# Conditioned transformer block: forget-gated attention, convolution mixing and convolutional feed-forward

A Trainium2 kernel in Tile, and a series of changes to it. Each change is traced through the code, then its result is given.

The first phase computes the conditioning vectors, normalizes and transposes `x`, and projects values, keys, queries and a gated convolution with split high and low operands, parking results in DRAM tiles. The attention phase runs 72 steps over 64 units of one head and two row tiles; within a step the generators `turn`, `scores`, `weights` and `values` work on different units, while `store` generators in `slow` write `m_at`. The last phase mixes `m_at`, `m_hi` and `m_lo` through `w_out` in `mixed`, then applies the feed-forward network in groups of column pairs. Matmuls accumulate in PSUM banks, the vector and scalar engines evacuate them, these two and the GPSIMD engine split the results, and DMAs move data to and from DRAM. Tracked data dependencies order readers after writers, pools limit the live tiles per tag, and `K` constrains the order of the instructions passed to it.

## The inputs

The reference program's inputs, by name, type and shape:

~~~text
x: float32 [1, 2048, 1024]
c: float32 [1, 1024]
w_ada: float32 [1, 1024, 6144]
b_ada: float32 [1, 6144]
norm1_g: float32 [1, 1024]
w_in: float32 [1, 1024, 3080]
b_forget: float32 [1, 8]
q_norm_g: float32 [1, 64]
k_norm_g: float32 [1, 64]
conv_mix_w: float32 [1, 3, 512]
w_out: float32 [1, 1024, 1024]
norm2_g: float32 [1, 1024]
w_up: float32 [1, 1024, 5632]
ffn_conv_w: float32 [1, 3, 5632]
w_down: float32 [1, 2816, 1024]
~~~

## The kernel

This version passes the check below.

~~~python
from contextlib import ExitStack
import concourse.bass as bass
import concourse.tile as tile
from concourse import mybir
from concourse.masks import make_identity
from concourse._compat import with_exitstack
F32 = mybir.dt.float32
F32R = mybir.dt.float32r
F16 = mybir.dt.float16
BF16 = mybir.dt.bfloat16
I32 = mybir.dt.int32
AF = mybir.ActivationFunctionType
ALU = mybir.AluOpType
AX = mybir.AxisListType
PSUM = bass.MemoryType.PSUM
DRAM = bass.MemoryType.DRAM
P = 128
S = 2048
D = 1024
H = 8
DH = 64
AW = 512
CD = 512
DFF = 2816
NT = S // P
KD = D // P
NPAIR = DFF // P
EPS = 1e-6
NEG = -1.0e38
LN_PS = 9.704060527839234
WU = (NT + 1) * P
WB = 6
LEAD = 2
MID = 7
GROUPS = ((0, 8), (8, 15), (15, 22))
@with_exitstack
def kernel_body(
    ctx: ExitStack,
    tc: tile.TileContext,
    x: bass.AP,
    c: bass.AP,
    w_ada: bass.AP,
    b_ada: bass.AP,
    norm1_g: bass.AP,
    w_in: bass.AP,
    b_forget: bass.AP,
    q_norm_g: bass.AP,
    k_norm_g: bass.AP,
    conv_mix_w: bass.AP,
    w_out: bass.AP,
    norm2_g: bass.AP,
    w_up: bass.AP,
    ffn_conv_w: bass.AP,
    w_down: bass.AP,
    out: bass.AP,
):
    nc = tc.nc
    V, A, G, T = nc.vector, nc.scalar, nc.gpsimd, nc.tensor
    x, c, out = x[0], c[0:1], out[0]
    w_ada, b_ada, w_in, w_out, w_up, w_down = w_ada[0], b_ada[0:1], w_in[0], w_out[0], w_up[0], w_down[0]
    b_forget, ffn_conv_w, conv_mix_w = b_forget[0:1], ffn_conv_w[0], conv_mix_w[0]
    const = ctx.enter_context(tc.tile_pool(name="const", bufs=1))
    dram = ctx.enter_context(tc.tile_pool(name="dram", bufs=1, space=DRAM))
    q_hi = dram.tile([P, 4, S], F32, name="q_hi")
    q_lo = dram.tile([P, 4, S], F32, name="q_lo")
    k_hi = dram.tile([P, 4, S], F32, name="k_hi")
    k_lo = dram.tile([P, 4, S], F32, name="k_lo")
    v_sc = dram.tile([S, AW], F32, name="v_sc")
    v16_sc = dram.tile([4, S, 2, P], F16, name="v16_sc")
    nf_sc = dram.tile([H, S], F32, name="nf_sc")
    m_at = [dram.tile([P, S], F32, name=f"m_at{i}") for i in range(4)]
    m_hi = [dram.tile([P, S], F32, name=f"m_hi{i}") for i in range(4)]
    m_lo = [dram.tile([P, S], F32, name=f"m_lo{i}") for i in range(4)]
    ident = const.tile([P, P], F32, name="ident")
    make_identity(nc, ident)
    ident_b = const.tile([P, P], BF16, name="ident_b")
    V.tensor_copy(ident_b, ident)
    ones = const.tile([P, P], F32, name="ones")
    V.memset(ones, 1.0)
    maskb = const.tile([P, P], BF16, name="maskb")
    V.memset(maskb, 0.0)
    G.affine_select(out=maskb, in_=maskb, pattern=[[-1, P]], compare_op=ALU.is_ge, fill=NEG, base=0, channel_multiplier=1)
    cst = const.tile([P, P], F32, name="cst")
    g2n = const.tile([P, KD], F32, name="g2n")
    fcw = const.tile([P, 132], F32, name="fcw")
    a1 = const.tile([P, KD], F32, name="a1")
    sh1 = const.tile([P, KD], F32, name="sh1")
    a2 = const.tile([P, KD], F32, name="a2")
    sh2 = const.tile([P, KD], F32, name="sh2")
    cact = const.tile([P, KD], F32, name="cact")
    gq = const.tile([P, 2], F32, name="gq")
    gates = const.tile([P, 2 * D], F32, name="gates")
    halo = const.tile([P, 2 * NPAIR, 2], F32, name="halo")
    G.memset(halo, 0.0)
    bf_b = const.tile([P, H], F32, name="bf_b")
    fg = const.tile([P, H, NT], F32, name="fg")
    vmax = const.tile([P, NT], F32, name="vmax")
    vs = const.tile([P, 1], F32, name="vs")
    vi = const.tile([P, 1], F32, name="vi")
    def rsqrt_steps(pool, v, n, tag):
        b = pool.tile([P, n], I32, tag=tag + "b", name=tag + "b")
        y = pool.tile([P, n], F32, tag=tag + "y", name=tag + "y")
        t = pool.tile([P, n], F32, tag=tag + "t", name=tag + "t")
        yield V.tensor_scalar(b, v.bitcast(I32), 1, None, op0=ALU.logical_shift_right)
        yield V.tensor_scalar(y.bitcast(I32), b, -1.0, 1597463007.0, op0=ALU.mult, op1=ALU.add)
        yield V.tensor_scalar(v, v, -0.5, None, op0=ALU.mult)
        for it in range(3):
            yield V.tensor_tensor(t, y, y, op=ALU.mult)
            yield V.tensor_tensor(t, t, v, op=ALU.mult)
            yield V.scalar_tensor_tensor(v if it == 2 else y, t, 1.5, y, op0=ALU.add, op1=ALU.mult)
    def rsqrt(*args):
        for _ in rsqrt_steps(*args):
            pass
    def pool_copy(dst, src):
        G.tensor_scalar(dst, src, 1.0, 0.0, op0=ALU.mult, op1=ALU.add)
    K = tc.keep_in_program_order
    def mm3(acc, ah, al, bh, bl, first, last, pin=True):
        for a, b, st, sp in ((ah, bh, first, False), (ah, bl, False, False), (al, bh, False, last)):
            ins = T.matmul(acc, lhsT=a, rhs=b, start=st, stop=sp)
            if pin:
                K(ins)
    st = ExitStack()
    end = ctx.enter_context(ExitStack())
    with ExitStack() as ph:
        hap = tc.tile_pool(name="ha", bufs=1, side="right")
        ha = hap.__enter__()
        wpool = ph.enter_context(tc.tile_pool(name="wpool", bufs=8))
        ps_t = ph.enter_context(tc.tile_pool(name="ps_t", bufs=2, space=PSUM))
        ps_m = ph.enter_context(tc.tile_pool(name="ps_m", bufs=6, space=PSUM))
        h_hi = [[None] * 4 for _ in range(KD)]
        h_lo = [[None] * 4 for _ in range(KD)]
        def alloc_h(pool, chunks):
            for k in range(KD):
                for i in chunks:
                    h_hi[k][i] = pool.tile([P, 512], F32R, name=f"hh{k}_{i}")
                    h_lo[k][i] = pool.tile([P, 512], F32R, name=f"hl{k}_{i}")
        alloc_h(ha, (0, 1))
        def w_slice(src, shape):
            raw = wpool.tile(shape, F32, tag="wr", name="wr", bufs=4)
            nc.sync.dma_start(raw, src)
            return w_split(raw, shape)
        def w_split(raw, shape, eng=V):
            hi = wpool.tile(shape, F32R, tag="wh", name="wh")
            lo = wpool.tile(shape, F32R, tag="wl", name="wl")
            A.activation(hi, raw, AF.Copy)
            eng.tensor_tensor(lo, raw, hi.bitcast(F32), op=ALU.subtract)
            return hi, lo
        with ExitStack() as pa:
            ap = pa.enter_context(tc.tile_pool(name="ap", bufs=1, side="right"))
            wap = tc.tile_pool(name="wap", bufs=4)
            wap_pool = wap.__enter__()
            sm = ap.tile([P, P], F32, name="sm")
            sm2 = ap.tile([P, P], F32, name="sm2")
            sm3 = ap.tile([P, P], F32, name="sm3")
            V.memset(sm, 0.0)
            V.memset(sm3, 0.0)
            rows = lambda v: v.rearrange("a (r k) -> (a r) k", k=P)
            nc.sync.dma_start(sm[64:72, :], rows(c))
            nc.sync.dma_start(sm[0:48, :], rows(b_ada))
            nc.sync.dma_start(sm[48:56, :], rows(norm1_g))
            x_t = []
            def load_x(ch):
                for i in range(4 * ch, 4 * ch + 4):
                    x_t.append((wap_pool if ch == 1 else ap).tile([P, D], F32, tag="x", name="x_t", bufs=4))
                    nc.sync.dma_start(x_t[i], x[i * P : (i + 1) * P, :])
            load_x(0)
            pt = ps_t.tile([P, 512], F32, tag="tr", name="pt")
            T.transpose(pt[:, 0:P], sm, ident)
            V.tensor_copy(cst[:, 0:72], pt[:, 0:72])
            cc = cst[:, 64:72]
            ce = ap.tile([P, KD], F32, name="ce")
            A.activation(ce, cc, AF.Exp, scale=-1.0)
            V.tensor_scalar(ce, ce, 1.0, None, op0=ALU.add)
            V.reciprocal(ce, ce)
            V.tensor_tensor(cact, cc, ce, op=ALU.mult)
            bg = ap.tile([P, KD], F32, name="bg")
            V.scalar_tensor_tensor(bg, cst[:, KD : 2 * KD], 1.0, cst[:, 48:56], op0=ALU.add, op1=ALU.mult)
            wv = []
            def modulation(j, other=()):
                other = iter(other)
                pmod = ps_t.tile([P, 512], F32, tag="tr", name="pmod")
                wa = wap_pool.tile([P, KD, 2 * P], F32, tag="wa", name="wa")
                for s in range(2):
                    nc.sync.dma_start(
                        wa[:, :, s * P : (s + 1) * P],
                        w_ada[:, s * D + j * P : s * D + (j + 1) * P].rearrange("(k p) n -> p k n", p=P),
                    )
                raw = wap_pool.tile([P, AW + H], F32, tag="wvr", name="wvr", bufs=4)
                nc.sync.dma_start(raw, w_in[j * P : (j + 1) * P, 2 * AW : 3 * AW + H])
                acc = [wap_pool.tile([P, 2 * P], F32, tag=f"mo{e}", name="acc", bufs=2) for e in range(2)]
                for k in range(KD):
                    a = acc[k % 2]
                    if k < 2:
                        K(V.tensor_scalar(a, wa[:, k, :], cact[:, k : k + 1], None, op0=ALU.mult))
                    else:
                        K(V.scalar_tensor_tensor(a, wa[:, k, :], cact[:, k : k + 1], a, op0=ALU.mult, op1=ALU.add))
                    for _ in range(2):
                        for ins in other:
                            K(ins)
                            break
                for ins in other:
                    K(ins)
                for s in range(2):
                    for e in range(2):
                        K(T.matmul(
                            pmod[:, s : s + 1], lhsT=acc[e][:, s * P : (s + 1) * P], rhs=ones[:, 0:1],
                            start=(e == 0), stop=(e == 1),
                        ))
                K(A.activation(sh1[:, j : j + 1], pmod[:, 0:1], AF.Identity, bias=cst[:, j : j + 1]))
                K(A.activation(
                    a1[:, j : j + 1], pmod[:, 1:2], AF.Identity,
                    bias=bg[:, j : j + 1], scale=cst[:, 48 + j : 49 + j],
                ))
                wv.append(w_split(raw, [P, AW + H], V if j % 2 else G))
            def normalize(ch):
                ss = ap.tile([P, 4], F32, tag="ss", name="ss", bufs=2)
                for t in range(4):
                    i = ch * 4 + t
                    junk = ap.tile([P, D], BF16, tag="junk", name="junk")
                    K(A.activation(junk, x_t[i], AF.Square, accum_out=ss[:, t : t + 1]))
                yield V.tensor_scalar(ss, ss, 1.0 / D, EPS, op0=ALU.mult, op1=ALU.add)
                yield from rsqrt_steps(ap, ss, 4, "r")
                for t in range(4):
                    i = ch * 4 + t
                    if ch < 1 and t % 2:
                        G.tensor_scalar(x_t[i], x_t[i], ss[:, t : t + 1], 0.0, op0=ALU.mult, op1=ALU.add)
                    else:
                        K(V.tensor_scalar(x_t[i], x_t[i], ss[:, t : t + 1], None, op0=ALU.mult))
            def transpose_in(ch, k):
                pt = ps_t.tile([P, 512], F32, tag="tr", name="pt")
                for t in range(4):
                    K(T.transpose(pt[:, t * P : (t + 1) * P], x_t[ch * 4 + t][:, k * P : (k + 1) * P], ident))
                hf32 = ap.tile([P, 512], F32, tag="hf", name="hf32", bufs=2)
                K(A.activation(hf32, pt, AF.Identity, bias=sh1[:, k : k + 1], scale=a1[:, k : k + 1]))
                pool_copy(h_hi[k][ch], hf32)
                rest = lambda: K((V if ch else G).tensor_tensor(h_lo[k][ch], hf32, h_hi[k][ch].bitcast(F32), op=ALU.subtract))
                if ch:
                    rest()
                return rest
            def value_products(pv, ch, t, k):
                ah, al = h_hi[k][ch][:, t * P : (t + 1) * P], h_lo[k][ch][:, t * P : (t + 1) * P]
                for n in range(2):
                    bh, bl = wv[k][0][:, n * 260 : (n + 1) * 260], wv[k][1][:, n * 260 : (n + 1) * 260]
                    mm3(pv[n][:, 0:260], ah, al, bh, bl, k == 0, k == KD - 1)
            def pin(norms):
                for ins in norms:
                    K(ins)
            early = [[ps_m.tile([P, 512], F32, tag="mm", name="pv") for _ in range(2)] for _ in range(3)]
            for k in range(KD + 2):
                if k < KD:
                    modulation(k, () if k else normalize(0))
                if 0 < k <= KD:
                    rest()
                if k < KD:
                    rest = transpose_in(0, k)
                if k == KD - 1:
                    load_x(1)
                    load_x(2)
                    norms = normalize(1)
                    next(norms)
                if k >= 2:
                    for t in range(3):
                        value_products(early[t], 0, t, k - 2)
            pin(norms)
            nc.sync.dma_start(bf_b, b_forget[0].partition_broadcast(P))
            nc.sync.dma_start(sm3[56:64, :], rows(norm2_g))
            nc.sync.dma_start(sm3[72:84, :], rows(conv_mix_w))
            for i, g in enumerate((q_norm_g, k_norm_g)):
                for j in range(2):
                    nc.sync.dma_start(sm3[84 + i : 85 + i, j * DH : (j + 1) * DH], g)
            fr = rows(ffn_conv_w)
            nc.sync.dma_start(sm2, fr[0:P, :])
            nc.sync.dma_start(sm3[86:90, :], fr[P:132, :])
            for ch in range(4):
                if ch == 1:
                    wap.__exit__(None, None, None)
                    alloc_h(ph.enter_context(tc.tile_pool(name="hb", bufs=1)), (2, 3))
                if ch == 2:
                    load_x(3)
                    for g, col in ((0, 2 * D), (1, 5 * D)):
                        nc.sync.dma_start(gates[:, g * D : (g + 1) * D], b_ada[0, col : col + D].partition_broadcast(P))
                for t in range(4):
                    i = ch * 4 + t
                    if (ch, t) == (2, 1):
                        pin(normalize(3))
                    if i < 3:
                        pv = early[i]
                    else:
                        pv = [ps_m.tile([P, 512], F32, tag="mm", name="pv") for _ in range(2)]
                        for k in range(KD):
                            value_products(pv, ch, t, k)
                            first = {3: 1, 6: 2, 11: 3}
                            if i in first and k >= 4:
                                transpose_in(first[i], k - 4)
                            elif i - 1 in first and k < 4:
                                transpose_in(first[i - 1], k + 4)
                            elif (i, k) == (4, 4):
                                pin(normalize(2))
                    if ch:
                        vt = ap.tile([P, AW], F32, tag="vt", name="vt", bufs=1)
                    else:
                        vt = wap_pool.tile([P, AW], F32, tag="wvr", name="vt", bufs=4)
                    K(A.activation(vt[:, 0:260], pv[0][:, 0:260], AF.Copy))
                    K(A.activation(vt[:, 260:AW], pv[1][:, 0:252], AF.Copy))
                    K(V.tensor_tensor(fg[:, :, i], pv[1][:, 252:260], bf_b, op=ALU.add))
                    K(V.tensor_reduce(vmax[:, i : i + 1], vt, axis=AX.X, op=ALU.max, apply_absolute_value=True))
                    nc.scalar.dma_start(v_sc[i * P : (i + 1) * P, :], vt)
            pt = ps_t.tile([P, 512], F32, tag="tr", name="pt")
            T.transpose(pt[:, 0:P], sm3, ident)
            T.transpose(pt[:, P : 2 * P], sm2, ident)
            V.tensor_copy(cst[:, 72:90], pt[:, 72:90])
            V.tensor_copy(g2n, pt[:, 56:64])
            V.tensor_copy(fcw[:, 0:P], pt[:, P : 2 * P])
            V.tensor_copy(fcw[:, P:132], pt[:, 86:90])
            V.tensor_scalar(gq[:, 0:1], cst[:, 84:85], 0.125, None, op0=ALU.mult)
            V.tensor_copy(gq[:, 1:2], cst[:, 85:86])
        bp = ph.enter_context(tc.tile_pool(name="bp", bufs=2))
        n = [P, P]
        f2 = fg.rearrange("p h t -> p (h t)")
        e_ = bp.tile(n, F32, name="e_", bufs=1)
        s_ = bp.tile(n, F32, name="s_", bufs=1)
        p_ = bp.tile(n, F32, name="p_", bufs=1)
        V.tensor_scalar(e_, f2, -1.0, None, op0=ALU.mult)
        V.tensor_tensor(e_, e_, f2, op=ALU.max)
        A.activation(e_, e_, AF.Exp, scale=-1.0)
        V.tensor_scalar(s_, e_, 2.0, None, op0=ALU.add)
        V.reciprocal(s_, s_)
        V.tensor_tensor(s_, s_, e_, op=ALU.mult)
        V.tensor_tensor(e_, s_, s_, op=ALU.mult)
        V.tensor_scalar(p_, e_, 1.0 / 17, None, op0=ALU.mult)
        for m in range(7, 0, -1):
            V.scalar_tensor_tensor(p_, p_, 1.0 / (2 * m + 1), e_, op0=ALU.add, op1=ALU.mult)
        V.scalar_tensor_tensor(p_, p_, 1.0, s_, op0=ALU.add, op1=ALU.mult)
        V.tensor_scalar(e_, f2, 0.0, None, op0=ALU.min)
        V.scalar_tensor_tensor(p_, p_, -2.0, e_, op0=ALU.mult, op1=ALU.add)
        tri = bp.tile(n, F32, name="tri", bufs=1)
        G.affine_select(out=tri, in_=ones, pattern=[[1, P]], compare_op=ALU.is_ge, fill=0.0, base=0, channel_multiplier=-1)
        blk = bp.tile([P, H, NT], F32, name="blk", bufs=1)
        G.affine_select(
            out=blk, in_=ones.rearrange("p (h t) -> p h t", h=H), pattern=[[-NT, H], [0, NT]],
            compare_op=ALU.is_ge, fill=0.0, base=0, channel_multiplier=1,
        )
        G.affine_select(
            out=blk, in_=blk, pattern=[[NT, H], [1, NT]], compare_op=ALU.is_gt, fill=0.0, base=0, channel_multiplier=-1,
        )
        G.affine_select(
            out=blk, in_=blk, pattern=[[NT, H], [0, NT]], compare_op=ALU.is_ge, fill=0.0, base=NT - 1,
            channel_multiplier=-1,
        )
        cum = bp.tile(n, F32, name="cum", bufs=1)
        def running_sum():
            pc = ps_t.tile([P, 512], F32, tag="tr", name="pc")
            K(T.matmul(pc[:, 0:P], lhsT=p_, rhs=tri, start=True, stop=True))
            V.tensor_copy(cum, pc[:, 0:P])
        def running_offset():
            po = ps_t.tile([P, 512], F32, tag="tr", name="po")
            K(T.matmul(po[:, 0:1], lhsT=blk.rearrange("p h t -> p (h t)"), rhs=cum[:, P - 1 : P], start=True, stop=True))
            off = bp.tile([P, 1], F32, name="off", bufs=1)
            V.tensor_copy(off, po[:, 0:1])
            V.tensor_scalar(cum, cum, off, -1.0, op0=ALU.add, op1=ALU.mult)
            nc.scalar.dma_start(nf_sc.rearrange("h (t k) -> (h t) k", k=P), cum)
        vr = bp.tile([1, 1], F32, name="vr", bufs=1)
        def largest_value():
            vm = bp.tile([P, 1], F32, name="vm", bufs=1)
            V.tensor_reduce(vm, vmax, axis=AX.X, op=ALU.max)
            pt = ps_t.tile([P, 512], F32, tag="tr", name="pt")
            K(T.transpose(pt[0:1, 0:P], vm, ident))
            V.tensor_reduce(vr, pt[0:1, 0:P], axis=AX.X, op=ALU.max)
        def value_scale():
            pt = ps_t.tile([P, 512], F32, tag="tr", name="pt")
            K(T.matmul(pt[:, 0:1], lhsT=ones[0:1, :], rhs=vr, start=True, stop=True))
            V.tensor_scalar(vs, pt[:, 0:1], 1.0e-30, None, op0=ALU.max)
            V.tensor_scalar(vs.bitcast(I32), vs.bitcast(I32), 0x7F800000, None, op0=ALU.bitwise_and)
            V.reciprocal(vs, vs)
            V.tensor_scalar(vs.bitcast(I32), vs.bitcast(I32), 0x7F800000, None, op0=ALU.bitwise_and)
            V.tensor_scalar(vs, vs, 16384.0, None, op0=ALU.mult)
            V.reciprocal(vi, vs)
        def value_tile(i):
            vt = bp.tile([P, AW], F32, tag="tf", name="vt")
            nc.sync.dma_start(vt, v_sc[i * P : (i + 1) * P, :])
            def split():
                vo = bp.tile([P, H, P], F16, tag="th", name="vo")
                v3 = vt.rearrange("p (h d) -> p h d", d=DH)
                A.activation(vo[:, :, 0:DH], v3, AF.Copy, scale=vs)
                V.scalar_tensor_tensor(vo[:, :, DH:P], v3, vs, vo[:, :, 0:DH], op0=ALU.mult, op1=ALU.subtract)
                nc.scalar.dma_start(
                    v16_sc[:, i * P : (i + 1) * P, :, :].rearrange("r p a d -> p r a d"),
                    vo.rearrange("p (r a) d -> p r a d", a=2),
                )
            return split
        splits = []
        def value_tiles(i):
            if splits:
                splits.pop()()
            if i < NT:
                splits.append(value_tile(i))
        def project(col, gain, dst_hi, dst_lo, hooks):
            w = [w_slice(w_in[k * P : (k + 1) * P, col : col + AW], [P, AW]) for k in range(KD)]
            def finish(i, qn):
                pt = ps_t.tile([P, 512], F32, tag="tr", name="pt")
                for j in range(4):
                    K(T.transpose(
                        pt[:, j * P : (j + 1) * P], qn[:, 2 * j : 2 * j + 2, :].rearrange("p h d -> p (h d)"), ident
                    ))
                tf = bp.tile([P, 512], F32, tag="tf", name="tf")
                th = bp.tile([P, 512], F32R, tag="th", name="th")
                tl = bp.tile([P, 512], F32R, tag="tl", name="tl")
                A.activation(tf, pt, AF.Copy, scale=gain)
                pool_copy(th, tf)
                V.tensor_tensor(tl, tf, th.bitcast(F32), op=ALU.subtract)
                for dst, src in ((dst_hi, th), (dst_lo, tl)):
                    nc.scalar.dma_start(
                        dst[:, :, i * P : (i + 1) * P], src.bitcast(F32).rearrange("p (j n) -> p j n", j=4)
                    )
            normed = []
            for i in range(NT):
                ch, t = divmod(i, 4)
                acc = ps_m.tile([P, 512], F32, tag="mm", name="acc")
                for k in range(KD):
                    ah, al = h_hi[k][ch][:, t * P : (t + 1) * P], h_lo[k][ch][:, t * P : (t + 1) * P]
                    mm3(acc, ah, al, w[k][0], w[k][1], k == 0, k == KD - 1)
                    if k == MID and len(normed) == 2:
                        finish(*normed.pop(0))
                a3 = acc.rearrange("p (h d) -> p h d", d=DH)
                sq = bp.tile([P, 512], F32, tag="z", name="sq")
                A.activation(sq, acc, AF.Square)
                r = bp.tile([P, H], F32, tag="r", name="r")
                V.tensor_reduce(r, sq.rearrange("p (h d) -> p h d", d=DH), axis=AX.X, op=ALU.add)
                V.tensor_scalar(r, r, 1.0 / DH, EPS, op0=ALU.mult, op1=ALU.add)
                rsqrt(bp, r, H, "rq")
                qn = bp.tile([P, H, DH], F32, tag="qn", name="qn")
                V.tensor_tensor(qn, a3, r.unsqueeze(2).broadcast_to([P, H, DH]), op=ALU.mult)
                normed.append((i, qn))
                if i in hooks:
                    hooks[i]()
                if col == 0:
                    value_tiles(i)
            def finish_last():
                finish(*normed.pop(0))
                if col == 0 and not normed:
                    value_tiles(NT)
            return finish_last
        def modulate(m):
            col, q = ((3, 0), (4, 1), (2, 2), (5, 3))[m // 4][0] * D, m % 4
            acc = bp.tile([P, 256], F32, tag="mo", name="mo", bufs=2)
            for k in range(KD):
                wm = bp.tile([P, 256], F32, tag="wm", name="wm")
                nc.sync.dma_start(wm, w_ada[k * P : (k + 1) * P, col + q * 256 : col + (q + 1) * 256])
                if k == 0:
                    V.tensor_scalar(acc, wm, cact[:, 0:1], None, op0=ALU.mult)
                else:
                    V.scalar_tensor_tensor(acc, wm, cact[:, k : k + 1], acc, op0=ALU.mult, op1=ALU.add)
            def columns():
                pm = ps_t.tile([P, 512], F32, tag="tr", name="pm")
                for u in range(2):
                    K(T.matmul(
                        pm[:, u : u + 1], lhsT=acc[:, u * P : (u + 1) * P], rhs=ones[:, 0:1], start=True, stop=True
                    ))
                j = q * 2
                if col == 3 * D:
                    V.tensor_tensor(sh2[:, j : j + 2], pm[:, 0:2], cst[:, 24 + j : 26 + j], op=ALU.add)
                else:
                    V.scalar_tensor_tensor(
                        a2[:, j : j + 2], pm[:, 0:2], 1.0, cst[:, 32 + j : 34 + j], op0=ALU.add, op1=ALU.add
                    )
                    V.tensor_tensor(a2[:, j : j + 2], a2[:, j : j + 2], g2n[:, j : j + 2], op=ALU.mult)
            def rows():
                o = (0 if col == 2 * D else D) + q * 256
                pm = ps_t.tile([P, 512], F32, tag="tr", name="pm")
                K(T.matmul(pm[:, 0:256], lhsT=ones, rhs=acc, start=True, stop=True))
                V.tensor_tensor(gates[:, o : o + 256], pm[:, 0:256], gates[:, o : o + 256], op=ALU.add)
            return columns if col in (3 * D, 4 * D) else rows
        pieces = []
        def piece():
            if pieces:
                pieces.pop(0)()
            if taken[1] < 16:
                pieces.append(modulate(taken[1]))
                taken[1] += 1
        taken = [0, 0]
        last_k = project(AW, gq[:, 1:2], k_hi, k_lo, {3: running_sum, 5: running_offset, 7: largest_value, 9: value_scale})
        last_q = project(0, gq[:, 0:1], q_hi, q_lo, {0: last_k, 1: last_k, 3: piece, 6: piece, 9: piece, 12: piece, 15: piece})
        def load_head(h):
            pr, r0 = h // 2, (h % 2) * DH
            r1 = r0 + DH
            tiles, loads = [], []
            for tag, srcs in (("kh", (k_hi, k_hi)), ("qs", (q_hi, q_lo)), ("kl", (k_lo,))):
                t = sp.tile([P, S], F32R, tag=tag, name=tag)
                for n, src in enumerate(srcs):
                    loads.append((t.bitcast(F32)[n * DH : (n + 1) * DH, :], src[r0:r1, pr, :]))
                tiles.append(t)
            t = sp.tile([P, S], F32, tag="nf", name="nf")
            loads.append((t, nf_sc[h].partition_broadcast(P)))
            return (*tiles, t), loads
        def issue(load):
            nc.scalar.dma_start(*load)
        for j in range(4):
            w = {}
            for name, col in (("x", 3 * AW + H), ("c", 3 * AW + H + 2 * CD), ("b", 3 * AW + H + CD)):
                w[name] = [
                    w_slice(
                        w_in[hf * 512 : (hf + 1) * 512, col + j * P : col + (j + 1) * P].rearrange("(k p) n -> p k n", p=P),
                        [P, 4, P],
                    )
                    for hf in range(2)
                ]
            zp = None
            for ch in range(4):
                if j == 3 and ch == 2:
                    hap.__exit__(None, None, None)
                    sp = st.enter_context(tc.tile_pool(name="sp", bufs=2, side="right"))
                    head, loads = load_head(0)
                    for ld in loads:
                        issue(ld)
                pr = {}
                for name in ("x", "c", "b"):
                    pr[name] = ps_m.tile([P, 512], F32, tag="mm", name="pr")
                    for k in range(KD):
                        wh, wl = w[name][k // 4]
                        mm3(pr[name], wh[:, k % 4, :], wl[:, k % 4, :], h_hi[k][ch], h_lo[k][ch], k == 0, k == KD - 1)
                        if (j, ch, k) == (0, 0, MID) and name in "xc":
                            last_q()
                z = bp.tile([P, 514], F32, tag="z", name="z")
                if ch == 0:
                    G.memset(z[:, 0:2], 0.0)
                else:
                    G.tensor_copy(z[:, 0:2], zp[:, 512:514])
                A.activation(z[:, 2:514], pr["x"], AF.Copy)
                V.tensor_tensor(z[:, 2:514], z[:, 2:514], pr["c"], op=ALU.mult)
                zp = z
                if j or ch:
                    piece()
                bt = bp.tile([P, 512], F32, tag="qn", name="bt")
                A.activation(bt, pr["b"], AF.Copy)
                y = bp.tile([P, 512], F32, tag="tf", name="y")
                cw = [cst[:, 72 + 4 * m + j : 73 + 4 * m + j] for m in range(3)]
                G.tensor_scalar(y, z[:, 0:512], cw[0], None, op0=ALU.mult)
                V.scalar_tensor_tensor(y, z[:, 1:513], cw[1], y, op0=ALU.mult, op1=ALU.add)
                V.scalar_tensor_tensor(y, z[:, 2:514], cw[2], y, op0=ALU.mult, op1=ALU.add)
                V.tensor_tensor(y, y, bt, op=ALU.mult)
                th = bp.tile([P, 512], F32R, tag="th", name="th")
                tl = bp.tile([P, 512], F32R, tag="tl", name="tl")
                A.activation(th, y, AF.Copy)
                V.tensor_tensor(tl, y, th.bitcast(F32), op=ALU.subtract)
                nc.scalar.dma_start(m_hi[j][:, ch * 512 : (ch + 1) * 512], th.bitcast(F32))
                nc.scalar.dma_start(m_lo[j][:, ch * 512 : (ch + 1) * 512], tl.bitcast(F32))
    with ExitStack() as ph:
        cs = ph.enter_context(tc.tile_pool(name="cs", bufs=6))
        cp = ph.enter_context(tc.tile_pool(name="cp", bufs=2))
        ps_s = st.enter_context(tc.tile_pool(name="ps_s", bufs=4, space=PSUM, side="right"))
        ps_x = ph.enter_context(tc.tile_pool(name="ps_x", bufs=2, space=PSUM))
        ps_o = ph.enter_context(tc.tile_pool(name="ps_o", bufs=2, space=PSUM))
        def load_values(pr):
            v16 = cp.tile([P, NT, 2, P], F16, tag="v16", name="v16")
            nc.scalar.dma_start(v16, v16_sc[pr].rearrange("(t p) a d -> p t a d", p=P))
            return v16
        v16 = [load_values(0)]
        chunks = []
        heads = {0: head}
        for h in range(H):
            for u in range(NT // 2):
                o0 = 0
                for i in (NT - 1 - u, u):
                    w = (i + 1) * P
                    for c0 in range(0, w, 512):
                        chunks.append((h, u, i, o0, c0, min(w - c0, 512), c0 + 512 >= w))
                    o0 += w
        products = []
        def product(g):
            while len(products) < min(g + 1, len(chunks)):
                h, u, i, o0, c0, cw, last = chunks[len(products)]
                kh, qs, kl, nf = heads[h]
                qt = qs[:, i * P : (i + 1) * P]
                ps = ps_s.tile([P, 512], F32, tag="s", name="ps")
                K(T.matmul(ps[:, 0:cw], lhsT=qt, rhs=kh[:, c0 : c0 + cw], start=True, stop=False))
                K(T.matmul(ps[:, 0:cw], lhsT=qt[0:DH, :], rhs=kl[0:DH, c0 : c0 + cw], start=False, stop=not last))
                if last:
                    K(T.matmul(ps[:, cw - P : cw], lhsT=ident_b, rhs=maskb, start=False, stop=True))
                products.append(ps)
        taken[0] = 0
        def scores(un):
            nf = heads[un["h"]][3]
            un["s"] = s_t = cs.tile([P, WU], F32, tag="s", name="s_t", bufs=4)
            un["parts"] = []
            late = None
            while taken[0] < len(chunks) and chunks[taken[0]][:2] == (un["h"], un["u"]):
                _, _, i, o0, c0, cw, last = chunks[taken[0]]
                product(taken[0] + LEAD)
                ps = products[taken[0]]
                products[taken[0]] = None
                taken[0] += 1
                if c0 == 0:
                    mx = cs.tile([P, 4], F32, tag="mx", name="mx")
                g = c0 // 512
                K(V.tensor_tensor_reduce(
                    out=s_t[:, o0 + c0 : o0 + c0 + cw], in0=ps[:, 0:cw], in1=nf[:, c0 : c0 + cw], scale=1.0,
                    scalar=-3.0e38 if g == 0 else mx[:, g - 1 : g],
                    op0=ALU.add, op1=ALU.max, accum_out=mx[:, g : g + 1],
                ))
                if late:
                    K(V.tensor_scalar(*late, -1.0, LN_PS, op0=ALU.mult, op1=ALU.add))
                    late = None
                if last:
                    nb = cs.tile([P, 1], F32, tag="nb", name="nb")
                    late = (nb, mx[:, g : g + 1])
                    l = cs.tile([P, 1], F32, tag="l", name="l", bufs=12)
                    un["parts"].append((i, i + 1, o0 // P, l, nb))
                yield
            K(V.tensor_scalar(*late, -1.0, LN_PS, op0=ALU.mult, op1=ALU.add))
        def weights(un):
            s_t = un["s"]
            for _, n, b0, l, nb in un["parts"]:
                cols = s_t[:, b0 * P : (b0 + n) * P]
                K(A.activation(cols, cols, AF.Exp, bias=nb, accum_out=l))
                yield
        def turn(un):
            s_t = un["s"]
            near = cp.tile([P, 2, WB, P], F16, tag="near", name="near", bufs=3)
            far = cp.tile([P, 2, NT + 1 - WB, P], F16, tag="far", name="far", bufs=3)
            un["t"] = near, far
            wide = cp.tile([P, 2, WU - WB * P], F16, tag="wide", name="wide", bufs=3)
            K(G.tensor_scalar(wide[:, 0, :], s_t[:, WB * P : WU], 1.0, 0.0, op0=ALU.mult, op1=ALU.add))
            K(G.tensor_tensor(wide[:, 1, :], s_t[:, WB * P : WU], wide[:, 0, :], op=ALU.subtract))
            nc.sync.dma_start_transpose(far.rearrange("p a b n -> p (a b) n"), wide.rearrange("p a n -> p (a n)"))
            late = []
            for b0 in range(0, WB, 4):
                nb = min(4, WB - b0)
                pt = ps_x.tile([P, 512], F32, tag="x", name="pt")
                for b in range(nb):
                    K(T.transpose(pt[:, b * P : (b + 1) * P], s_t[:, (b0 + b) * P : (b0 + b + 1) * P], ident))
                th, tl = [near[:, a, b0 : b0 + nb, :].rearrange("p b n -> p (b n)") for a in range(2)]
                K(A.activation(th, pt[:, 0 : nb * P], AF.Copy))
                late.append((tl, pt[:, 0 : nb * P], th))
            yield
            for tl, pt, th in late:
                K(V.tensor_tensor(tl, pt, th, op=ALU.subtract))
                yield
            for _, _, _, l, _ in un["parts"]:
                K(V.reciprocal(l, l))
        def values(un):
            near, far = un["t"]
            h = un["h"]
            r0 = (h % 2) * DH
            for i, n, b0, l, _ in un["parts"]:
                po = ps_o.tile([P, DH], F32, tag="o", name="po")
                for b in range(n):
                    g = b0 + b
                    t = near[:, :, g, :] if g < WB else far[:, :, g - WB, :]
                    for a, v, st, sp in ((0, 0, b == 0, False), (0, DH, False, False), (1, 0, False, b == n - 1)):
                        K(T.matmul(po, lhsT=t[:, a, :], rhs=v16[h // 2][:, b, h % 2, v : v + DH], start=st, stop=sp))
                    if b % 4 == 3:
                        yield
                K(A.activation(un["at"][:, i, r0 : r0 + DH], po, AF.Copy, scale=l))
                yield
        def store(at, pr, chs):
            for ch in chs:
                pt = ps_x.tile([P, 512], F32, tag="x", name="pt")
                for t in range(4):
                    K(T.transpose(pt[:, t * P : (t + 1) * P], at[:, ch * 4 + t, :], ident))
                tm = cp.tile([P, 512], F32, tag="tm", name="tm", bufs=2)
                K(A.activation(tm, pt, AF.Copy, scale=vi))
                nc.scalar.dma_start(m_at[pr][:, ch * 512 : (ch + 1) * 512], tm)
                yield
        units = []
        slow = []
        nu = NT // 2
        for s in range(H * nu + 8):
            h, u = divmod(s, nu)
            run = []
            if h < H:
                if u == 0:
                    loads = []
                    if h + 1 < H:
                        heads[h + 1], loads = load_head(h + 1)
                    if h % 2 == 0:
                        if h:
                            v16.append(load_values(h // 2))
                        at = cp.tile([P, NT, P], F32, tag="at", name="at")
                elif h + 1 < H:
                    if u <= len(loads):
                        issue(loads[u - 1])
                units.append({"h": h, "u": u, "at": at})
            for back, stage in ((2, turn), (0, scores), (1, weights), (4, values)):
                if 0 <= s - back < H * nu:
                    run.append(stage(units[s - back]))
            if s >= 16 and s % 16 in (0, 4):
                slow.append(store(units[s - 5]["at"], (s - 16) // 16, (0, 3) if s % 16 == 0 else (1, 2)))
            if s == H * nu:
                st.close()
                fq = end.enter_context(tc.tile_pool(name="fq", bufs=2, side="right"))
                ps_d = end.enter_context(tc.tile_pool(name="ps_d", bufs=4, space=PSUM, side="right"))
            n = 0
            while run or n < 3:
                run = [g for g in run if next(g, 1) is None]
                n += 1
                if n == 3:
                    slow = [g for g in slow if next(g, 1) is None]
        for g in slow:
            for _ in g:
                pass
    with ExitStack() as ph:
        fp = ph.enter_context(tc.tile_pool(name="fp", bufs=2))
        ps_u = ph.enter_context(tc.tile_pool(name="ps_u", bufs=3, space=PSUM))
        ps_n = ph.enter_context(tc.tile_pool(name="ps_n", bufs=1, space=PSUM))
        def row_weights(src):
            raw = fq.tile([P, 512], F32, tag="dr", name="dr", bufs=3)
            nc.sync.dma_start(raw, src)
            hi = fq.tile([P, 512], F32R, tag="dh", name="dh", bufs=3)
            lo = fq.tile([P, 512], F32R, tag="dl", name="dl", bufs=3)
            A.activation(hi, raw, AF.Copy)
            V.tensor_tensor(lo, raw, hi.bitcast(F32), op=ALU.subtract)
            return hi, lo
        def mixed(Q):
            x1 = fq.tile([P, 4, D], F32, tag="x1", name="x1")
            for hf in range(2):
                n0 = hf * 512
                acc = [ps_d.tile([P, 512], F32, tag="d", name="acc") for _ in range(4)]
                for k in (4, 5, 6, 7, 0, 1, 2, 3):
                    mh = fq.tile([P, 512], F32R, tag="mh", name="mh", bufs=3)
                    ml = fq.tile([P, 512], F32R, tag="ml", name="ml", bufs=3)
                    cols = slice(Q * 512, (Q + 1) * 512)
                    if k < 4:
                        mf = fq.tile([P, 512], F32, tag="mf", name="mf", bufs=2)
                        nc.sync.dma_start(mf, m_at[k][:, cols])
                        A.activation(mh, mf, AF.Copy)
                        V.tensor_tensor(ml, mf, mh.bitcast(F32), op=ALU.subtract)
                    else:
                        nc.sync.dma_start(mh.bitcast(F32), m_hi[k - 4][:, cols])
                        nc.sync.dma_start(ml.bitcast(F32), m_lo[k - 4][:, cols])
                    wh, wl = row_weights(w_out[k * P : (k + 1) * P, n0 : n0 + 512])
                    for t in range(4):
                        mm3(acc[t], mh[:, t * P : (t + 1) * P], ml[:, t * P : (t + 1) * P], wh, wl, k == 4, k == 3, False)
                if hf == 0:
                    for t in range(4):
                        r = Q * 4 + t
                        nc.sync.dma_start(x1[:, t, :], x[r * P : (r + 1) * P, :])
                for t in range(4):
                    g = fp.tile([P, 512], F32, tag="g", name="g")
                    V.tensor_tensor(g, acc[t], gates[:, n0 : n0 + 512], op=ALU.mult)
                    G.tensor_tensor(x1[:, t, n0 : n0 + 512], x1[:, t, n0 : n0 + 512], g, op=ALU.add)
            return x1
        def norm2(x1):
            ss = fp.tile([P, 4], F32, tag="ss", name="ss")
            for t in range(4):
                junk = fp.tile([P, D], BF16, tag="junk", name="junk", bufs=1)
                A.activation(junk, x1[:, t, :], AF.Square, accum_out=ss[:, t : t + 1])
            V.tensor_scalar(ss, ss, 1.0 / D, EPS, op0=ALU.mult, op1=ALU.add)
            rsqrt(fp, ss, 4, "r")
            hh = [fp.tile([P, 512], F32R, tag=f"hh{k}", name="hh", bufs=1) for k in range(KD)]
            hl = [fp.tile([P, 512], F32R, tag=f"hl{k}", name="hl", bufs=1) for k in range(KD)]
            for q in range(2):
                xn = []
                for t in range(2):
                    xt = fp.tile([P, D], F32, tag="xn", name="xn")
                    V.tensor_scalar(xt, x1[:, 2 * q + t, :], ss[:, 2 * q + t : 2 * q + t + 1], None, op0=ALU.mult)
                    xn.append(xt)
                for k2 in range(4):
                    pt = ps_n.tile([P, 512], F32, tag="n", name="pt")
                    for u in range(2):
                        k = 2 * k2 + u
                        for t in range(2):
                            T.transpose(pt[:, u * 256 + t * P : u * 256 + (t + 1) * P], xn[t][:, k * P : (k + 1) * P], ident)
                    for u in range(2):
                        k = 2 * k2 + u
                        hf = fp.tile([P, 256], F32, tag="hf", name="hf")
                        A.activation(
                            hf, pt[:, u * 256 : (u + 1) * 256], AF.Identity, bias=sh2[:, k : k + 1], scale=a2[:, k : k + 1]
                        )
                        o = slice(q * 256, (q + 1) * 256)
                        pool_copy(hh[k][:, o], hf)
                        V.tensor_tensor(hl[k][:, o], hf, hh[k][:, o].bitcast(F32), op=ALU.subtract)
            return hh, hl
        def up(ct, hh, hl):
            raw = fp.tile([P, KD, P], F32, tag="ur", name="ur", bufs=3)
            nc.sync.dma_start(raw, w_up[:, ct * P : (ct + 1) * P].rearrange("(k p) n -> p k n", p=P))
            wh = fp.tile([P, KD, P], F32R, tag="uh", name="uh")
            wl = fp.tile([P, KD, P], F32R, tag="ul", name="ul")
            A.activation(wh, raw, AF.Copy)
            V.tensor_tensor(wl, raw, wh.bitcast(F32), op=ALU.subtract)
            acc = ps_u.tile([P, 512], F32, tag="u", name="acc")
            for k in range(KD):
                mm3(acc, wh[:, k, :], wl[:, k, :], hh[k], hl[k], k == 0, k == KD - 1, False)
            u = fp.tile([P, 514], F32, tag="u", name="u")
            G.tensor_copy(u[:, 0:2], halo[:, ct, :])
            A.activation(u[:, 2:514], acc, AF.Copy)
            G.tensor_copy(halo[:, ct, :], u[:, 512:514])
            y = fp.tile([P, 512], F32, tag="cv", name="y", bufs=3)
            cw = [fcw[:, m * 44 + ct : m * 44 + ct + 1] for m in range(3)]
            V.tensor_scalar(y, u[:, 0:512], cw[0], None, op0=ALU.mult)
            V.scalar_tensor_tensor(y, u[:, 1:513], cw[1], y, op0=ALU.mult, op1=ALU.add)
            V.scalar_tensor_tensor(y, u[:, 2:514], cw[2], y, op0=ALU.mult, op1=ALU.add)
            return y
        def pair(i, slot, hh, hl):
            yg = up(i, hh, hl)
            yv = up(NPAIR + i, hh, hl)
            A.activation(yg, yg, AF.Silu)
            G.tensor_tensor(yv, yg, yv, op=ALU.mult)
            yh = fp.tile([P, 512], F32R, tag=f"yh{slot}", name="yh", bufs=1)
            yl = fp.tile([P, 512], F32R, tag=f"yl{slot}", name="yl", bufs=1)
            A.activation(yh, yv, AF.Copy)
            V.tensor_tensor(yl, yv, yh.bitcast(F32), op=ALU.subtract)
            return yh, yl
        def down(lo, hi, ys, x1):
            for hf in range(2):
                n0 = hf * 512
                acc = [ps_d.tile([P, 512], F32, tag="d", name="acc") for _ in range(4)]
                for i in range(lo, hi):
                    wh, wl = row_weights(w_down[i * P : (i + 1) * P, n0 : n0 + 512])
                    yh, yl = ys[i - lo]
                    for t in range(4):
                        mm3(acc[t], yh[:, t * P : (t + 1) * P], yl[:, t * P : (t + 1) * P], wh, wl, i == lo, i == hi - 1, False)
                for t in range(4):
                    g = fp.tile([P, 512], F32, tag="g", name="g")
                    V.tensor_tensor(g, acc[t], gates[:, D + n0 : D + n0 + 512], op=ALU.mult)
                    G.tensor_tensor(x1[:, t, n0 : n0 + 512], x1[:, t, n0 : n0 + 512], g, op=ALU.add)
        x1 = mixed(0)
        hh, hl = norm2(x1)
        x1n = mixed(1)
        for Q in range(4):
            for gi, (lo, hi) in enumerate(GROUPS):
                ys = [pair(i, i - lo, hh, hl) for i in range(lo, hi)]
                last = gi == len(GROUPS) - 1
                if last and Q < 3:
                    if Q:
                        x1n = mixed(Q + 1)
                    hh, hl = norm2(x1n)
                down(lo, hi, ys, x1)
            nc.sync.dma_start(out[Q * 512 : (Q + 1) * 512, :].rearrange("(t p) d -> p t d", p=P), x1)
            if Q < 3:
                x1 = x1n
_INS = ["x", "c", "w_ada", "b_ada", "norm1_g", "w_in", "b_forget", "q_norm_g", "k_norm_g", "conv_mix_w", "w_out",
        "norm2_g", "w_up", "ffn_conv_w", "w_down"]
_OUTS = [((1, 2048, 1024), "float32")]
def kernel(**inputs):
    import numpy as _np
    import concourse.bacc as _bacc
    import concourse.tile as _tile
    from concourse import mybir as _mybir
    from concourse.bass_utils import run_bass_kernel_spmd as _run
    nc = _bacc.Bacc("TRN2", target_bir_lowering=False, num_devices=1)
    arrays, args = {}, []
    for name in _INS:
        a = _np.ascontiguousarray(inputs[name])
        arrays[f"in_{name}_dram"] = a
        args.append(nc.dram_tensor(f"in_{name}_dram", a.shape, _mybir.dt.from_np(a.dtype), kind="ExternalInput").ap())
    for i, (shape, dtype) in enumerate(_OUTS):
        dt = _mybir.dt.from_np(_np.dtype(dtype))
        args.append(nc.dram_tensor(f"out_{i}_dram", shape, dt, kind="ExternalOutput").ap())
    with _tile.TileContext(nc) as tc:
        kernel_body(tc, *args)
    r = _run(nc, [arrays], core_ids=[0])
    return r.results[0]["out_0_dram"]
~~~

## The check

Each version is built for the chip and then run in the instruction-level simulator with its race detector on. The run must end, and the outputs must be finite and agree with the reference within bounds. A version can fail by a data race (a PSUM bank conflict among them), a semaphore race, a deadlock, NaN or inf, wrong values, a read of memory that it has not written, or a refusal by the build. The simulator fills memory that was never written with NaN and refuses most reads of bytes that still belong to an earlier tile. Tile gives a tile its slot at its first write; tiles of one tag take their slots in the order in which the code first writes them, while other ready work may be reordered; a deadlock over slots is found when the kernel is built.

## Change 1, to the kernel above

~~~diff
--- before.py
+++ after.py
@@ -30,8 +30,11 @@
 LN_PS = 9.704060527839234
 WU = (NT + 1) * P
 WB = 6
-LEAD = 2
+XA = 128
+LEAD = 1
+GROUP = 2
 MID = 7
+AHEAD = 1
 GROUPS = ((0, 8), (8, 15), (15, 22))
 @with_exitstack
 def kernel_body(
@@ -200,12 +203,11 @@
                             break
                 for ins in other:
                     K(ins)
+                K(V.tensor_tensor(acc[0], acc[0], acc[1], op=ALU.add))
                 for s in range(2):
-                    for e in range(2):
-                        K(T.matmul(
-                            pmod[:, s : s + 1], lhsT=acc[e][:, s * P : (s + 1) * P], rhs=ones[:, 0:1],
-                            start=(e == 0), stop=(e == 1),
-                        ))
+                    K(T.matmul(
+                        pmod[:, s : s + 1], lhsT=acc[0][:, s * P : (s + 1) * P], rhs=ones[:, 0:1], start=True, stop=True
+                    ))
                 K(A.activation(sh1[:, j : j + 1], pmod[:, 0:1], AF.Identity, bias=cst[:, j : j + 1]))
                 K(A.activation(
                     a1[:, j : j + 1], pmod[:, 1:2], AF.Identity,
~~~

The change replaces the two accumulating matmuls per `pmod` column in `modulation` with a vector add of `acc[1]` into `acc[0]` and one matmul, lowers `LEAD` to 1, and adds unused constants. Two things are to be checked: whether each `pmod` column keeps its full sum when the other column's matmul also carries `start=True`, and whether `product` has issued each `ps` before `scores` reads it.

`pmod` is a `[P, 512]` F32 tile, one 2 KiB bank. `acc[0]` gathers the four even `k` terms and `acc[1]` the four odd ones. `K(V.tensor_tensor(acc[0], acc[0], acc[1], op=ALU.add))` follows them, and the matmuls depend on its output, so `acc[0]` holds all eight terms when they read it. The matmul for `s == 1` clears written-bits over the whole bank; the Trainium skill's page "PSUM — Partial Sum Buffer" states that this clears bits, not data. Column 0 is complete after its single matmul and nothing accumulates into it later, so both columns reach the activations whole.

`product(taken[0] + LEAD)` loops until `products` holds `min(taken[0] + 2, 320)` entries, 320 being the number of chunks. Entry `taken[0]` is therefore present at `ps = products[taken[0]]`, for the last chunk too. Two `ps` tiles are issued ahead of their readers, against four slots in `ps_s`. The chunk ahead belongs to the next head only at the end of `u == 7`, and that head's six loads are issued at `u` 1 to 6.

Verdict: it passes the check.

Result: the version passed the check.

## Change 2, to the kernel above

~~~diff
--- before.py
+++ after.py
@@ -715,6 +715,7 @@
             for hf in range(2):
                 n0 = hf * 512
                 acc = [ps_d.tile([P, 512], F32, tag="d", name="acc") for _ in range(4)]
+                ops = []
                 for k in (4, 5, 6, 7, 0, 1, 2, 3):
                     mh = fq.tile([P, 512], F32R, tag="mh", name="mh", bufs=3)
                     ml = fq.tile([P, 512], F32R, tag="ml", name="ml", bufs=3)
@@ -728,8 +729,13 @@
                         nc.sync.dma_start(mh.bitcast(F32), m_hi[k - 4][:, cols])
                         nc.sync.dma_start(ml.bitcast(F32), m_lo[k - 4][:, cols])
                     wh, wl = row_weights(w_out[k * P : (k + 1) * P, n0 : n0 + 512])
-                    for t in range(4):
-                        mm3(acc[t], mh[:, t * P : (t + 1) * P], ml[:, t * P : (t + 1) * P], wh, wl, k == 4, k == 3, False)
+                    ops.append((mh, ml, wh, wl))
+                    for t in () if k == 2 else range(4):
+                        for o in ops:
+                            a, b = [m[:, t * P : (t + 1) * P] for m in o[:2]]
+                            mm3(acc[t], a, b, *o[2:], k == 4, o is ops[-1] and k == 3, False)
+                    if k != 2:
+                        ops = []
                 if hf == 0:
                     for t in range(4):
                         r = Q * 4 + t
~~~

The change makes `mixed` hold the operands of `k == 2` and issue their matmuls together with those of `k == 3`, row tile by row tile. Two things are to be checked: whether each `acc[t]` receives all eight `k` products with one opening start and one closing stop, and whether the three slots each of `mh`, `ml`, `dh` and `dl` suffice for operands held across two iterations.

`for t in () if k == 2 else range(4)` makes no pass at `k == 2` and leaves that tuple in `ops`; every other `k` sends all collected tuples to `mm3` and empties `ops`. Each `acc[t]` thus receives `k` = 4, 5, 6, 7, 0, 1 singly, then 2 and 3 together: eight products of three matmuls, 24 in all. `k == 4` opens the first, with one tuple in `ops`. `o is ops[-1] and k == 3` is false for the held tuple and true for the newer one, so the stop falls on the 24th. Each `acc[t]` fills its own bank in `ps_d`, so the starts do not touch one another.

The two tuples hold two of three slots of each tag. The `mh` of `k == 2` needs that of `k == 7` to be released, and that of `k == 3` needs that of `k == 0`. The matmuls reading those older tiles stand earlier in the code and need no held operand. The same count holds for `ml`, `dh` and `dl`. `mf` and `dr` are read only by the splits, so the held matmuls keep none of them.

Verdict: it passes the check.

Result: the version passed the check.

## Change 3, to the kernel above

~~~diff
--- before.py
+++ after.py
@@ -695,9 +695,6 @@
                 n += 1
                 if n == 3:
                     slow = [g for g in slow if next(g, 1) is None]
-        for g in slow:
-            for _ in g:
-                pass
     with ExitStack() as ph:
         fp = ph.enter_context(tc.tile_pool(name="fp", bufs=2))
         ps_u = ph.enter_context(tc.tile_pool(name="ps_u", bufs=3, space=PSUM))
~~~

The change deletes the loop after the attention steps that ran every generator left in `slow` to its end. Two things are to be checked: whether the `store` appended at step 68 writes both its chunks of `m_at[3]` within the remaining steps, and whether the inner loop reaches `n == 3` in every step where `slow` holds a generator.

The steps are `s` = 0 to 71, and stores for pair 3 are appended at `s == 64` with chunks `(0, 3)` and at `s == 68` with `(1, 2)`, each before the inner loop of its step. A `store` writes one chunk per advance and yields after it. The one from step 64 writes at 64 and 65. The one from step 68 writes columns 512:1024 at step 68 and 1024:1536 at step 69, and ends at its third advance in step 70. Two steps separate its last write from the end, and all four chunks of `m_at[3]` are issued before `mixed(0)`.

The advance stands under `if n == 3:`, and `n` grows by one per pass. From `s == 68` on, `0 <= s - back < H * nu` fails for every `back`, since `H * nu` is 64, so `run` is empty. `while run or n < 3` makes three passes even then, and a step with longer generators passes `n == 3` exactly once. Every step therefore advances `slow` once, and the list is empty before step 71.

Verdict: it passes the check.

Result: the version passed the check.

## Change 4, on top of change 3

~~~diff
--- before.py
+++ after.py
@@ -690,7 +690,7 @@
                 fq = end.enter_context(tc.tile_pool(name="fq", bufs=2, side="right"))
                 ps_d = end.enter_context(tc.tile_pool(name="ps_d", bufs=4, space=PSUM, side="right"))
             n = 0
-            while run or n < 3:
+            while run:
                 run = [g for g in run if next(g, 1) is None]
                 n += 1
                 if n == 3:
~~~

The change shortens the inner loop's condition from `run or n < 3` to `run`, in a version with no loop over `slow` after the steps. Two things are to be checked: whether `slow` is still advanced in the steps after the last `values` generator ends, and whether every column chunk of `m_at[3]` is written before `mixed` loads it.

`run` receives a stage only when `0 <= s - back < H * nu`, with `H * nu` equal to 64 and the largest `back` 4. The last generator is `values` of unit 63, at `s == 67`. In steps 68 to 71 `run` starts empty, `while run:` makes no pass, and `n` stays 0. The line under `if n == 3:` is not reached, so `slow` stands still in these four steps, and no line after them advances it.

The store appended at `s == 64` covers chunks `(0, 3)`. In steps 64 to 67 `values` yields at least five times, so `n` passes 3 and columns 0:512 and 1536:2048 of `m_at[3]` are written at steps 64 and 65. The store appended at `s == 68` covers `(1, 2)`; its generator body never begins, and columns 512:1536 have no writer.

`mixed(0)` loads columns 0:512. `mixed(1)` at `k == 3` issues `nc.sync.dma_start(mf, m_at[k][:, cols])` for columns 512:1024, where all 128 × 512 elements are memory that was never written.

Verdict: it produces NaN or inf.

Result: the version produced NaN or inf.

~~~text
NonfiniteError: m_at3_70 has 65536 nan elements, 100%
~~~

## Change 5, to the kernel above

~~~diff
--- before.py
+++ after.py
@@ -194,10 +194,9 @@
                         K(V.tensor_scalar(a, wa[:, k, :], cact[:, k : k + 1], None, op0=ALU.mult))
                     else:
                         K(V.scalar_tensor_tensor(a, wa[:, k, :], cact[:, k : k + 1], a, op0=ALU.mult, op1=ALU.add))
-                    for _ in range(2):
-                        for ins in other:
+                    for ins in (next(other, None), next(other, None)):
+                        if ins:
                             K(ins)
-                            break
                 for ins in other:
                     K(ins)
                 for s in range(2):
@@ -211,7 +210,7 @@
                     a1[:, j : j + 1], pmod[:, 1:2], AF.Identity,
                     bias=bg[:, j : j + 1], scale=cst[:, 48 + j : 49 + j],
                 ))
-                wv.append(w_split(raw, [P, AW + H], V if j % 2 else G))
+                wv.append(w_split(raw, [P, AW + H], G))
             def normalize(ch):
                 ss = ap.tile([P, 4], F32, tag="ss", name="ss", bufs=2)
                 for t in range(4):
~~~

The change makes `modulation` draw two instructions from `other` before passing either to `K`, and puts every `w_split` subtraction of `modulation` on `G`. Two things are to be checked: whether `K` receives the last `rsqrt_steps` instruction before the `x_t` scalings in `normalize` that read its `ss`, and whether each `lo` from `G` is complete before `value_products` reads it.

`normalize(0)` yields 13 instructions: one on `ss`, then three and nine from `rsqrt_steps`. Its tail, reached by the next draw, itself calls `K` on the vector scalings of `x_t[0]` and `x_t[2]`. Two draws per `k` leave the 13th and that tail for `k == 6`. The tuple is built before its loop body runs, so `K` receives both scalings first and the 13th instruction after them. The 13th writes `ss`, which the scalings read: the scalings wait for it by data, and it waits behind them by `K` order. Neither can issue.

Each `lo` has a data dependency to its reader, and `wl` has eight slots for eight slices. The subtraction on `G` touches SBUF only. That place holds.

The update at `k == 7` in `modulation(0)` follows in `K` order, so its `wa` is never released. Modulations 0 to 3 hold all four `wa` slots, and the fifth load waits. `x_t[0]` to `x_t[3]` keep the four `x` slots of `ap`. `value_products` never runs, so eight `wh` stay held, four `wr` behind them: a deadlock.

Verdict: it deadlocks.

Result: the version deadlocked.

~~~text
DeadlockException: Deadlock detected!
Tile wa_397 (needed by I-398, InstDMACopy from kernel.py::184) is waiting for a slot of tag 'wa' (without tag= or offset=, a tile's tag is its name) of pool 'wap' (bufs=4); all of that tag's slots are held by wa_193, wa_256, wa_291, wa_344.
Tile x_t_598 (needed by I-599, InstDMACopy from kernel.py::165) is waiting for a slot of tag 'x' of pool 'ap' (bufs=4); all of that tag's slots are held by x_t_168, x_t_170, x_t_172, x_t_174.
Tile wh_1809 (needed by I-1811, InstActivation from kernel.py::145) is waiting for a slot of tag 'wh' (without tag= or offset=, a tile's tag is its name) of pool 'wpool' (bufs=8); all of that tag's slots are held by wh_243, wh_277, wh_312, wh_365, wh_418, wh_471, wh_524, wh_577.
[cut]
~~~

## Change 6, to the kernel above

~~~diff
--- before.py
+++ after.py
@@ -690,7 +690,7 @@
                 fq = end.enter_context(tc.tile_pool(name="fq", bufs=2, side="right"))
                 ps_d = end.enter_context(tc.tile_pool(name="ps_d", bufs=4, space=PSUM, side="right"))
             n = 0
-            while run or n < 3:
+            while run:
                 run = [g for g in run if next(g, 1) is None]
                 n += 1
                 if n == 3:
~~~

The change shortens the inner loop's condition from `run or n < 3` to `run`, leaving the loop over `slow` after the steps in place. Two things are to be checked: whether each `store` not advanced within the steps still writes its chunks of `m_at` before `mixed` reads them, and whether the `at`, `tm` and `ps_x` tiles that such a `store` uses are still available when it runs.

In steps 4 to 67 `run` holds a `values` generator, which yields at least five times, so `n` passes 3 and `slow` advances once per step. The store appended at `s == 64` therefore writes chunks 0 and 3 of `m_at[3]` at steps 64 and 65. From `s == 68` on `run` is empty and `while run:` makes no pass, so the store appended there, with chunks `(1, 2)`, is not advanced within the steps. The lines `for g in slow:` and `for _ in g:` then run it to its end and write columns 512:1536. They stand before `mixed(0)`, and the loads of `m_at` depend on those writes.

Its `at` is the tile of heads 6 and 7, the fourth and last of tag `at`, which has two slots; no later tile takes its place. The unit writing its last rows, unit 63, finishes `values` at step 67. `st.close()` releases only `sp` and `ps_s`. `cp` and `ps_x` belong to `ph`, whose `with` block encloses the final loop, and the two chunks need two `tm` and two `ps_x` tiles, against two slots each.

Verdict: it passes the check.

Result: the version passed the check.
